# A change to a kernel

A Trainium2 kernel in Tile. Each change is traced through the code before it is run; then its result is given, and at the end why.

## The inputs

From the reference program:

~~~python
D_MODEL = 1024
BATCH = 1
SEQ = 1024
DEPTH = 1
DEC_BATCH = 8
DEC_SEQ = 8
PAST_LEN = 4096
PAGE_SIZE = 128
HEAD_DIM = 64
ATTN_W = D_MODEL // 2
CONV_W = D_MODEL // 4
POOL_W = D_MODEL - ATTN_W - CONV_W
MIX_W = ATTN_W + CONV_W + POOL_W
N_Q_HEADS = ATTN_W // HEAD_DIM
N_KV_HEADS = 2
Q_PER_KV = N_Q_HEADS // N_KV_HEADS
KV_W = N_KV_HEADS * HEAD_DIM
N_BRANCH = 3
CONV_HEADS = CONV_W // HEAD_DIM
CONV_K = 3
CONV_BUF = CONV_K - 1
POOL_WINDOWS = (2, 4, 8, 16)
POOL_GROUPS = len(POOL_WINDOWS)
POOL_GW = POOL_W // POOL_GROUPS
POOL_BUF = max(POOL_WINDOWS) - 1
CMP_BLOCK = 32
CMP_STRIDE = 16
SLC_BLOCK = 64
N_SLC = 16
WINDOW = 512
SLC_QBLOCK = 64
WIN_QBLOCK = 128
FFN_HIDDEN = -(-(8 * D_MODEL) // (3 * 256)) * 256
IN_WIDTHS = (ATTN_W,) + (KV_W,) * 6 + (N_Q_HEADS * N_BRANCH,) + (CONV_W,) * 3 + (POOL_W,)
IN_W = sum(IN_WIDTHS)
IN_SPLITS = tuple(np.cumsum(IN_WIDTHS)[:-1].tolist())
EPS = 1e-6
NEG = -1e30
FORCE = 1e4
ATTN_SCALE = HEAD_DIM ** -0.5
~~~

The reference program's inputs, by name, type and shape:

~~~text
x_prompt: float32 [1, 1024, 1024]
x_sample: float32 [8, 8, 1024]
cache_nsa_kv: float32 [1, 320, 128, 4, 2, 64]
state_win_kv: float32 [1, 8, 512, 2, 2, 64]
state_conv: float32 [1, 8, 2, 256]
state_pool: float32 [1, 8, 15, 256]
page_table: int32 [8, 32]
c_prompt: float32 [1, 1024]
c_sample: float32 [8, 1024]
norm_mix: float32 [1, 1024]
norm_ffn: float32 [1, 1024]
w_ada: float32 [1, 1024, 6144]
b_ada: float32 [1, 6144]
w_in: float32 [1, 1024, 2328]
w_out: float32 [1, 1024, 1024]
q_norm: float32 [1, 64]
k_norm: float32 [1, 3, 64]
cmp_pe: float32 [1, 2, 32, 64]
cmp_w1: float32 [1, 2, 2048, 64]
cmp_w2: float32 [1, 2, 64, 64]
conv_w: float32 [1, 3, 256]
conv_bias: float32 [1, 256]
pool_w: float32 [1, 4, 64, 64]
pool_scale: float32 [1, 256]
w_up: float32 [1, 1024, 5632]
w_down: float32 [1, 2816, 1024]
~~~

## The kernel

This version passes the check below. Parts that the changes do not touch are left out, as marked.

~~~python
from contextlib import ExitStack
import concourse.bass as bass
import concourse.tile as tile
from concourse import mybir
from concourse._compat import with_exitstack
F32 = mybir.dt.float32
F32R = mybir.dt.float32r
BF16 = mybir.dt.bfloat16
I32 = mybir.dt.int32
AF = mybir.ActivationFunctionType
OP = mybir.AluOpType
AX = mybir.AxisListType
PSUM = bass.MemoryType.PSUM
DRAM = bass.MemoryType.DRAM
P = 128
D = 1024
KT = D // P
SEQ = 1024
NB = 8
NT = 8
NS = NB * NT
T = SEQ + NS
CHUNKS = [(0, 384), (384, 384), (768, 320)]
HID = 2816
NH = HID // P
PAGES = 32
NPOOL = 320
PAST = 4096
NCMP = 255
# ... lines 30 to 35 stand in the diff
    "yT": (P, KT, T),
    "kcvcT": (P, 2, T),
    "kskwT": (P, 2, T),
    "vtok": (9, P, 256),
    "winKV": (NB, P, 4, 256),
    "convP": (P, 2, 2),
    "convS": (P, 2, NB, 2),
    "poolP": (P, 2, 15),
    "poolS": (P, 2, NB, 15),
}
class Kernel:
    def __init__(self, ctx, tc, ins, outs):
        self.ctx, self.tc, self.nc, self.i, self.o = ctx, tc, tc.nc, ins, outs
        self.ps_ctx = None
        self.t = {"pe": 0.0, "act": 0.0, "dve": 0.0, "pool": 0.0, "dma": 0.0}
        self.table = None
        self.tasks = []
    def use(self, eng, cost, ready=0.0, table=None):
        if table is not None and table != self.table:
            self.table = table
            cost += 1.3
        self.t[eng] = max(self.t[eng], ready) + cost
        return self.t[eng]
    def spawn(self, prio, gen):
        self.tasks.append([prio if callable(prio) else lambda: prio, 0.0, gen])
    def run(self, *tasks):
        for prio, gen in tasks:
# ... lines 63 to 72 stand in the diff
                self.tasks.remove(task)
    def hold(self, test):
        n = 0
        while not test():
            n += 1
            assert n < 100000
            yield self.t["pe"] + 0.25
    def ready(self, tag):
        return min(self.free[tag]) if self.free[tag] else self.t["pe"] + 0.25
    def take(self, tag):
        f = self.free[tag]
        f.remove(min(f))
        return self.bank(tag)
    def give(self, tag, t):
        self.free[tag].append(t)
    def bank_of(self, tag):
        while not self.free[tag] or min(self.free[tag]) > self.t["pe"]:
            yield self.ready(tag)
        return self.take(tag)
    def mm(self, out, lhsT, rhs, start, stop):
# ... lines 93 to 110 left out
    def evac(self, out, in_, n, ready=None):
        r = self.t["pe"] if ready is None else ready
# ... lines 113 to 117 left out
    def split(self, hi, lo, src, n, ready=0.0, eng=None):
        self.nc.scalar.activation(hi, src, AF.Copy)
        r = self.use("act", 0.09 + n * 0.00084, ready)
        (eng or self.nc.vector).tensor_tensor(lo, src, hi.bitcast(F32), op=OP.subtract)
# ... lines 122 to 131 left out
    def pool(self, name, side="right", **kw):
        return self.tc.tile_pool(name=name, bufs=1, side=side, reuse_waits="tile", **kw)
    def constants(self):
        nc, i = self.nc, self.i
        c = self.ctx.enter_context(self.pool("const", "left"))
        self.c = c
        self.dram = self.ctx.enter_context(self.tc.tile_pool(name="dram", bufs=1, space=DRAM))
# ... lines 139 to 142 left out
        self.pt = c.tile([1, NB * PAGES], I32, name="pt")
# ... lines 144 to 265 left out
    def ada_rounds(self, pool, rs, bufs, eng, tag, margin=0.0):
# ... lines 267 to 270 left out
        def load(i):
            if i < len(steps):
# ... lines 273 to 275 left out
                for g in range(4):
                    t = pool.tile([P, KT // 2, P], F32, name="wada", bufs=bufs)
                    eng.dma_start(t, self.i["wada"][r * 4 + g, :, kh * 4:kh * 4 + 4, hf * P:(hf + 1) * P])
                    W[i].append(t)
                W[i].append(self.use("dma", 2.9, self.t["pe"]) + 2.5)
# ... lines 281 to 315 left out
    def square_sum(self, pool, ss, x, k, n, ready):
# ... lines 317 to 319 left out
        r = self.use("act", 0.09 + n * 0.00084, ready, table="silu")
# ... lines 321 to 324 left out
    def modulate(self, pool, x, c0, n, s, sh, hi, lo, ss, at, tag="b"):
# ... lines 326 to 335 left out
        for k in range(KT):
# ... lines 337 to 339 left out
            if np_ < n:
                v = t[:, np_:n].rearrange("p (b t) -> p b t", t=NT)
                nc.vector.tensor_tensor(v, v, s[:, k, 1:9][:, :, None].to_broadcast([P, NB, NT]), op=OP.mult)
                nc.vector.tensor_tensor(v, v, sh[:, k, 1:9][:, :, None].to_broadcast([P, NB, NT]), op=OP.add)
# ... lines 344 to 346 left out
            at[k] = self.split(hi[:, k, :n], lo[:, k, :n], t[:, :n], n, r)
            if k % 2:
                yield self.t["dve"] - 1.0
    def norm_load(self, pool, c):
# ... lines 351 to 353 left out
        return x, self.use("dma", n * 4096 / 363e3, self.t["pe"]) + 2.0
# ... lines 355 to 360 left out
    def compress_setup(self, pool):
        nc = self.nc
        self.w1 = self.stream_tile()
        w1 = self.w1.rearrange("p a (b m) -> p (a b) m", m=P)
        self.w1 = w1
        nc.sync.dma_start(w1, self.i["w1"].rearrange("p v k m -> p (v k) m"))
        for x in range(2):
            self.compress_load(x)
        yield self.use("dma", 2.9, self.t["pe"]) + 2.5
        acc = yield from self.bank_of("b")
        for kv in range(2):
            for k in range(KT):
                self.mm(acc[:, 2 * kv:2 * kv + 2], w1[:, kv * KT + k, :], self.pe[:, kv, k, :], k == 0, k == KT - 1)
        pa = pool.tile([P, 4], F32, name="pe_a")
        nc.vector.tensor_copy(pa, acc[:, 0:4])
        self.give("b", self.use("dve", 0.1, self.t["pe"]))
        self.pec = self.c.tile([P, 1], F32, name="pec")
        pv = pool.tile([P, 1], F32, name="pe_v")
        nc.vector.tensor_copy(pv[0:64], pa[64:128, 1:2])
        nc.vector.tensor_copy(pv[64:128], pa[0:64, 3:4])
        nc.vector.tensor_tensor(self.pec[0:64], pa[0:64, 0:1], pv[0:64], op=OP.add)
        nc.vector.tensor_tensor(self.pec[64:128], pa[64:128, 2:3], pv[64:128], op=OP.add)
# ... lines 383 to 390 stand in the diff
        for eng, et, a, m in ((nc.sync, E.SP, 0, n - share), (nc.gpsimd, E.Pool, n - share, share)):
            if m:
                _, regs = nc.values_load_multi_w_load_instructions(
                    self.pt[0:1, b * PAGES + p0 + a:b * PAGES + p0 + a + m], engines=[et], min_val=0,
# ... lines 395 to 402 stand in the diff
            self.raw[i] = (t, self.gather(t, "cacheA", i // 4, i % 4 * 8, 8, 3))
    def compress(self, pool, batches, ahead):
        nc = self.nc
        last = batches[-1] * 4 + 3 + ahead
        yield from self.hold(lambda: self.ada_loaded >= 8)
        if self.w1 is None:
            yield from self.compress_setup(pool)
        for b in batches:
            vt = pool.tile([P, 2, 256], F32, name="vt")
            pre = pool.tile([P, 2, 256], F32, name="pre")
            nc.vector.memset(pre[:, :, 255:256], 0.0)
            for half in range(2):
                uv = (yield from self.bank_of("S")).rearrange("p (v n) -> p v n", v=2)
                for q in range(2):
                    i = b * 4 + half * 2 + q
                    self.compress_load(i)
                    t, at = self.raw[i]
                    yield at
                    rv = t.rearrange("p n (v k c) -> p v k n c", v=2, k=KT)
                    for kv in range(2):
                        for k in range(KT):
                            self.mm(uv[:, kv, q * 128:(q + 1) * 128], self.w1[:, kv * KT + k, :], rv[:, kv, k],
                                    k == 0, k == KT - 1)
                    del self.raw[i]
                    if i + 2 <= last:
                        self.compress_load(i + 2)
                src = uv.rearrange("p v (n g c) -> p v g n c", g=2, c=8)
                dst = slice(half * 16, half * 16 + 16)
                for g in range(2):
                    vg = vt.rearrange("p g (n c) -> p g n c", c=8)[:, g, dst]
                    nc.scalar.activation(vg[0:64], src[64:128, 0, g], AF.Copy)
                    nc.scalar.activation(vg[64:128], src[0:64, 1, g], AF.Copy)
                    pg = pre.rearrange("p g (n c) -> p g n c", c=8)[:, g, dst]
                    nc.vector.tensor_copy(pg[0:64], src[0:64, 0, g])
                    nc.vector.tensor_copy(pg[64:128], src[64:128, 1, g])
                r = max(self.use("act", 0.7, self.t["pe"]), self.use("dve", 0.8, self.t["pe"]))
                self.give("S", r)
            self.spawn(0, self.compress_post(pool, b, vt, pre, r))
    def compress_post(self, pool, b, vt, pre, r):
        nc = self.nc
        nc.vector.tensor_tensor(pre[:, :, 0:255], pre[:, :, 0:255], vt[:, :, 1:256], op=OP.add)
        r = self.use("dve", 0.7, r)
        nc.scalar.activation(vt, pre, AF.Silu, bias=self.pec[:, 0:1])
        yield self.use("act", 0.7, r, table="silu") + 0.2
        o = []
        for t in self.cmp_tags:
            o.append((yield from self.bank_of(t)))
        for kv in range(2):
            s = slice(64 * kv, 64 * kv + 64)
            for g in range(2):
                self.mm(o[kv][64 * g:64 * g + 64, 0:256], self.w2[s, :], vt[s, g, :], True, True)
        sq = pool.tile([P, 256], F32, name="ksq")
        nc.scalar.activation(sq, o[0][:, 0:256], AF.Square)
        vc = pool.tile([P, 256], F32, name="vcT")
        nc.vector.tensor_copy(vc, o[1][:, 0:256])
        self.use("dve", 0.35, self.t["pe"])
        ko = pool.tile([P, 256], F32, name="ko")
        nc.scalar.activation(ko, o[0][:, 0:256], AF.Copy)
        r = self.use("act", 0.55, self.t["pe"])
        for t in self.cmp_tags:
            self.give(t, r)
        yield r + 0.2
        m = yield from self.bank_of(self.cmp_tags[0])
        self.mm(m[:, 0:256], self.mean_h, sq, True, True)
        for h in range(2):
            self.tr(m[:, 256 + h * P:256 + (h + 1) * P], vc[:, h * P:(h + 1) * P])
        kv = pool.tile([P, 2, 256], F32, name="kvo")
        nc.vector.tensor_copy(kv[:, :, P:2 * P], m[:, 256:512].rearrange("p (h d) -> p h d", h=2))
        self.use("dve", 0.35, self.t["pe"])
        nc.scalar.activation(sq, m[:, 0:256], AF.Sqrt, bias=self.eps[:, 0:1])
        r = self.use("act", 0.4, self.t["pe"], table="sqrt")
        self.give(self.cmp_tags[0], r)
        nc.vector.reciprocal(sq, sq)
        nc.vector.scalar_tensor_tensor(kv[:, :, 0:P], ko.rearrange("p (h c) -> p h c", h=2),
# ... lines 477 to 480 left out
        self.cmp_done = b + 1
    def weights(self, pool, srcs, bufs=2, raw_bufs=2, lo_eng=None):
        nc = self.nc
        st = {"l": 0, "s": 0, "g": 0, "raw": {}, "hl": {}}
        def load():
            i = st["l"]
            if i < len(srcs):
                t = pool.tile([P, D], F32, name="w_raw", bufs=raw_bufs)
                nc.sync.dma_start(t, srcs[i])
                st["raw"][i] = (t, self.use("dma", 1.45, self.t["pe"]) + 2.0)
                st["l"] += 1
        def split():
            i = st["s"]
            if i < len(srcs):
                if i >= st["l"]:
                    load()
                t, at = st["raw"].pop(i)
                hi = pool.tile([P, D], F32R, name="w_hi", bufs=bufs)
                lo = pool.tile([P, D], F32R, name="w_lo", bufs=bufs)
                r = self.split(hi, lo, t, D, at, lo_eng)
                v = lambda a: a.rearrange("p (k m) -> p k m", m=P)
                st["hl"][i] = (v(hi), v(lo), r)
                st["s"] += 1
        def get():
            i = st["g"]
            if i >= st["s"]:
                split()
            st["g"] += 1
            return st["hl"].pop(i)
        return load, split, get
    def project(self, w, h, ch, n):
        acc = self.bank()
        for k in range(KT):
            self.mm3(acc[:, :n], (w[0][:, k], w[1][:, k]), (h[ch][0][:, k, :n], h[ch][1][:, k, :n]),
                     k == 0, k == KT - 1)
        return acc[:, :n]
    def token_part(self, pool, h):
        nc = self.nc
        hi = pool.tile([P, KT, 280], F32R, name="wt_hi")
# ... lines 520 to 526 stand in the diff
            c0 = j * P if j < 8 else T - P
            ch = next(k for k, (a, n) in enumerate(CHUNKS) if a <= c0 and c0 + P <= a + n)
            yield from self.hold(lambda: self.h_done > ch)
            yield max(self.h_at[ch])
            s = slice(c0 - CHUNKS[ch][0], c0 - CHUNKS[ch][0] + P)
            acc = self.bank()
            for k in range(KT):
                self.mm3(acc[:, :280], (h[ch][0][:, k, s], h[ch][1][:, k, s]), (hi[:, k], lo[:, k]),
                         k == 0, k == KT - 1)
            self.evac(self.vt[:, j, 0:256], acc[:, 0:256], 256)
            nc.vector.tensor_copy(self.gates[:, j, :], acc[:, 256:280])
            self.use("dve", 0.1)
            nc.gpsimd.dma_start(self.o["vtok"][j], self.vt[:, j, 0:256])
            yield 0.0
        nc.scalar.activation(self.gates, self.gates, AF.Sigmoid)
        self.use("act", 0.4, table="sigmoid")
    def head_norm(self, pool, out, acc, n, gain, tag="b", done=None):
        nc = self.nc
        sq = pool.tile([P, 384], F32, name="h_sq", bufs=2)
        nc.scalar.activation(sq[:, :n], acc, AF.Square)
# ... lines 547 to 559 left out
    def conv_steps(self, pool, j):
        nc = self.nc
        u = pool.tile([P, 2 + SEQ], F32, name="u")
        us = pool.tile([P, NB, 2 + NT], F32, name="us")
# ... lines 564 to 573 left out
        def ch_(ch, acc):
# ... lines 575 to 579 left out
            if np_ < n:
                nc.vector.tensor_tensor(us[:, :, 2:], r(acc, np_, n), r(cgs[ch], np_, n), op=OP.mult)
                parts.append((r(y, np_, n), lambda k: us[:, :, k:k + NT]))
# ... lines 583 to 596 left out
    def pooling_steps(self, pool, j):
# ... lines 598 to 604 left out
        E = L + NB * 23
# ... lines 606 to 609 left out
        def step(ch, acc):
# ... lines 611 to 616 left out
            if ch == 2:
                self.spawn(0, finish(r))
        def finish(r):
# ... lines 620 to 623 left out
            def double(dst, src, sh, rows):
                nc.vector.tensor_tensor(dst[rows, sh:], src[rows, sh:], src[rows, :E - sh], op=OP.add)
                nc.vector.tensor_copy(dst[rows, :sh], src[rows, :sh])
# ... lines 627 to 645 left out
            for c0, n in CHUNKS:
                m = self.bank()
                np_ = min(n, SEQ - c0)
                self.mm(m[:, :np_], pw, e[:, 15 + c0:15 + c0 + np_], True, True)
                if np_ < n:
                    self.mm(m[:, np_:n], pw, es[:, :, 15:], True, True)
                y = pool.tile([P, 384], F32, name="py")
                nc.scalar.activation(y[:, :n], m[:, :n], AF.Copy, scale=self.poolsc[:, j:j + 1])
                self.use("act", 0.22 + n * 0.001, self.t["pe"])
                nc.gpsimd.dma_start(self.mix_d[:, 6 + j, c0:c0 + n], y[:, :n])
            self.pooled += 1
        return step
    def input_projection(self, h):
        nc = self.nc
        yield from self.hold(lambda: self.ada_done)
        zp_ = self.pool("zout", "left")
        zp = zp_.__enter__()
        self.vt = zp.tile([P, 9, 256], F32, name="vt_")
        self.gates = zp.tile([P, 9, 24], F32, name="gates")
        self.q = zp.tile([P, 4, T], F32, name="q")
        self.zout = zp_
        with self.pool("tok", "left") as tp:
            yield from self.token_part(tp, h)
        order = ["kc", "vc", "cg0", "ch0", "bg0", "cg1", "ch1", "bg1", "p0", "p1", "ks", "kw", "q0", "q1", "q2", "q3"]
        self.ada2 = self.pool("ada2", "left")
        self.ada_pool = self.ada2.__enter__()
        with self.pool("z", "left") as z, self.pool("hn") as hn:
            load, split, get = self.weights(z, [self.i["win"][ORDER.index(n)] for n in order], raw_bufs=2, bufs=2)
            def tiles(names, step):
                for nm in names:
                    w = get()
                    load()
                    for ch, (c0, n) in enumerate(CHUNKS):
                        yield max(w[2], max(self.h_at[ch]))
                        acc = self.project(w, h, ch, n)
                        step(nm, ch, acc, c0, n)
                        if ch == 0:
                            split()
            def kcv(nm, ch, acc, c0, n):
                self.evac(self.kcv[:, nm == "vc", c0:c0 + n], acc, n)
            def qk(nm, ch, acc, c0, n):
                if nm[0] == "q":
                    out, gain, done = self.q[:, int(nm[1]), c0:c0 + n], self.qgain[:, 0:1], None
                else:
                    j = int(nm == "kw")
                    out, gain = self.ksw[:, j, c0:c0 + n], self.kgain[:, 1 + j:2 + j]
                    done = lambda: nc.gpsimd.dma_start(self.o["kskwT"][:, j, c0:c0 + n], out)
                self.spawn(0, self.head_norm(hn, out, acc, n, gain, done=done))
            load()
            load()
            split()
            self.spawn(0.5, self.late_ada())
            yield from tiles(["kc", "vc"], kcv)
            nc.gpsimd.dma_start(self.o["kcvcT"], self.kcv)
            with self.pool("conv") as cv:
                for j in range(2):
                    st = dict(zip(("cg", "ch", "bg"), self.conv_steps(cv, j)))
                    yield from tiles([n + str(j) for n in ("cg", "ch", "bg")],
                                     lambda nm, ch, acc, c0, n: st[nm[:2]](ch, acc))
            with self.pool("pooling") as pl:
                self.pooled = 0
                for j in range(2):
                    step = self.pooling_steps(pl, j)
                    yield from tiles(["p" + str(j)], lambda nm, ch, acc, c0, n: step(ch, acc))
                yield from tiles(["ks", "kw", "q0", "q1", "q2", "q3"], qk)
                yield from self.hold(lambda: self.pooled == 2 and self.heads == 18 and 5 in self.ada_at)
        self.ada2.__exit__(None, None, None)
    def late_ada(self):
        yield from self.ada_rounds(self.ada_pool, range(2, 6), 4, self.nc.sync, "b", 3.0)
    def compress_prompt(self, pool, ap):
        nc = self.nc
        w1 = pool.tile([P, 2, 32, 64], F32, name="w1g")
        for kv in range(2):
            for g in range(2):
                s = slice(64 * g, 64 * g + 64)
                nc.sync.dma_start(w1[s, kv], self.i["w1p"][kv])
        w2b = []
        for kv in range(2):
            t = pool.tile([P, P], F32, name="w2b", bufs=2)
            nc.gpsimd.memset(t, 0.0)
            for g in range(2):
                s = slice(64 * g, 64 * g + 64)
                nc.sync.dma_start(t[s, s], self.i["w2"][64 * kv:64 * kv + 64])
            w2b.append(t)
        db = pool.tile([P, 2, 64], F32, name="db")
        for kv in range(2):
            s = slice(64 * kv, 64 * kv + 64)
            for g in range(2):
# ... lines 734 to 737 left out
        r = self.use("dma", 7.0, self.t["pe"]) + 2.5
# ... lines 739 to 744 left out
        for t in ("a", "t"):
            acc.append((yield from self.bank_of(t)))
# ... lines 747 to 756 left out
        for kv in range(2):
# ... lines 758 to 766 left out
        at = pool.tile([P, P], F32, name="pat")
        nc.vector.tensor_copy(at, tr[:, :P])
# ... lines 769 to 772 left out
        self.mm(o[:, 0:64], w2b[0], at[:, 0:64], True, True)
        o2 = yield from self.bank_of("t")
        self.mm(o2[0:64, 0:P], at[:, 64:128], w2b[1], True, True)
# ... lines 776 to 781 left out
    def key_stacks(self, a, n, srcs):
        nc = self.nc
        for j in range(2):
            for g in range(2):
# ... lines 786 to 788 left out
                src = srcs[j][s]
                nc.scalar.activation(kh[s, a:a + n], src, AF.Copy)
                r = self.use("act", 0.09 + n * 0.00084)
                nc.scalar.activation(kh[d, a:a + n], src, AF.Copy)
                self.use("act", 0.09 + n * 0.00084)
                nc.vector.tensor_tensor(kl[s, a:a + n], src, kh[s, a:a + n].bitcast(F32), op=OP.subtract)
# ... lines 795 to 797 left out
    def prompt_attention(self, pool):
        units = [(j, half, br) for j in range(8) for half in range(2) for br in ("slc", "win")]
        self.acc = None
        yield self.stacks_at
        for u, (j, half, br) in enumerate(units):
            if half == 0 and br == "slc":
                self.query_stack(pool, j)
            yield from self.hold(lambda: self.v_done >= u - 1)
            yield from self.scores(pool, u, j, half, br)
    def query_stack(self, pool, j):
        nc = self.nc
        qs = pool.tile([P, 2, 4, P], F32R, name="qs", bufs=2)
        for g in range(2):
            s = slice(64 * g, 64 * g + 64)
            d = slice(64 - 64 * g, 128 - 64 * g)
            src = self.q[s, :, j * P:(j + 1) * P]
            nc.scalar.activation(qs[s, g], src, AF.Copy)
            nc.vector.tensor_tensor(qs[d, g], src, qs[s, g].bitcast(F32), op=OP.subtract)
# ... lines 816 to 818 left out
    def scores(self, pool, u, j, half, br):
# ... lines 820 to 836 left out
        for a, b in zip(cut, cut[1:]):
            ka = max(a, 64)
            parts = [(0, ka - off, ka - a, b - ka, mask[:, m0 + ka:m0 + b])]
            if a == 0:
                parts.append((1, 0, 0, nc_, zc))
            banks.append(([(a, 0, b - a)], parts))
        if br == "win" and j == 7:
            n = cut[-1] - cut[-2]
            banks[-1][0].append((0, n, 64))
            banks[-1][1].append((1, nw, n, nc_, zc))
        Pt = pool.tile([P, 4, SEQ], F32, name="P", bufs=2)
        ready = 0.0
        for h in range(4):
            g, r = h // 2, 2 * half + h % 2
            kh, kl = self.K[kj, g]
            st = pool.tile([P, 2, 4], F32, name="st", bufs=8)
            for x, (pieces, parts) in enumerate(banks):
                S = yield from self.bank_of("S")
                for (a, p0, n) in pieces:
                    self.mm(S[:, p0:p0 + n], qs[:, g, r], kh[:, a:a + n], True, False)
                    self.mm(S[:, p0:p0 + n], qs[:, g, r], kl[:, a:a + n], False, True)
                t = self.t["pe"] + 0.1
                for (y, col, p0, n, mk) in parts:
                    z = x if y == 0 else 0
                    nc.vector.tensor_tensor_reduce(out=Pt[:, h, col:col + n], in0=S[:, p0:p0 + n], in1=mk, scale=-1.0,
                                                   scalar=3e38, op0=OP.add, op1=OP.min, accum_out=st[:, y, z:z + 1])
                    t = self.use("dve", 0.07 + n * 0.00105, t)
                self.give("S", t)
            if len(banks) == 2:
                nc.vector.tensor_tensor(st[:, 0, 0:1], st[:, 0, 0:1], st[:, 0, 1:2], op=OP.min)
                t = self.use("dve", 0.07)
            for y, (b, col, n) in enumerate(seg):
                Ps, sy = Pt[:, h, col:col + n], st[:, y]
# ... lines 870 to 878 left out
                ready = self.use("pool", 0.24 + n * 0.00084, td + 0.1)
            yield 0.0
        self.spawn(0, self.values(pool, u, j, half, br, Pt, seg, ready + 0.1))
    def values(self, pool, u, j, half, br, Pt, seg, ready):
        nc = self.nc
        w0 = max(0, j - 4)
        tiles = []
        for (b, col, n) in seg:
            if b == 0:
                tiles.append((col, n, [self.vcp[0:n, 64 * g:64 * g + 64] for g in range(2)]))
            else:
                for t in range(n // P):
                    kt = t + (w0 if b == 2 else 0)
                    vo = 0 if b == 1 else P
                    tiles.append((col + t * P, P, [self.vt[:, kt, vo + 64 * g:vo + 64 * g + 64] for g in range(2)]))
        yield ready
        yield from self.hold(lambda: self.v_done == u)
# ... lines 896 to 899 left out
        def pv():
            x, n, v, pt, _ = q.pop(0)
            for g in range(2):
                self.mm(A[64 * g:64 * g + 64, 0:256], v[g], pt[:n, 256 * g:256 * g + 256],
                        br == "slc" and x == 0, br == "win" and x == len(tiles) - 1)
        for x, (col, n, v) in enumerate(tiles):
# ... lines 906 to 909 left out
            at = self.evac(pt[:n], tr[:n], 512)
            self.give("t", at)
            q.append((x, n, v, pt, at))
# ... lines 913 to 922 left out
    def sample_setup(self, pool):
        nc = self.nc
        self.qb = pool.tile([P, NB, 64], F32, name="qb")
# ... lines 926 to 936 left out
    def sample_select(self, pool, p, st):
# ... lines 938 to 941 left out
        st.update(part=part, nm=nm, den=den)
        kv = []
        yield from self.hold(lambda: self.cmp_done >= 2 * p + 2)
        for b2 in range(2):
            t = pool.tile([P, 2, 256], F32, name="kvc", bufs=2)
            nc.sync.dma_start(t, self.cmp_d[2 * p + b2])
            kv.append(t)
        yield self.use("dma", 1.5, self.t["pe"]) + 2.5
# ... lines 950 to 994 left out
        st["bias"] = bias
        gr = pool.tile([P, 3], F32, name="gr", bufs=2)
        nc.vector.tensor_reduce(gr, ga, axis=AX.X, op=OP.add)
        st["gr"] = gr
        st["at"] = self.use("dve", 1.3, self.t["pe"]) + 0.2
        self.give("a", st["at"] - 0.8)
# ... lines 1001 to 1003 left out
        for j in range(2):
            self.tr(tr[0:64, 256 + j * P:256 + (j + 1) * P], sn[:, j])
        ct = pool.tile([P, 4, P], F32, name="ct")
        nc.scalar.activation(ct[:, 0:2], tr[:, 0:256].rearrange("p (h c) -> p h c", h=2), AF.Copy)
        nc.scalar.activation(ct[64:128, 2:4], tr[0:64, 256:512].rearrange("p (h c) -> p h c", h=2), AF.Copy)
        r = self.use("act", 0.6, self.t["pe"])
        self.give("t", r)
        yield r + 0.2
        o = yield from self.bank_of("a")
        for b2 in range(2):
            r = self.rows(b2)
            for h in range(2):
                n = P if h == 0 else NCMP - P
                self.mm(o[r, 0:P], ct[:n, h, r], kv[b2][:n, h, P:2 * P], h == 0, h == 1)
        nc.scalar.activation(part[:, 11], o[:, 0:P], AF.Copy)
        self.give("a", self.use("act", 0.2, self.t["pe"]))
        o = yield from self.bank_of("t")
        for j in range(2):
            for b2 in range(2):
                r = self.rows(b2)
# ... lines 1024 to 1034 stand in the diff
        else:
            self.nc.sync.dma_start(kv.rearrange("p (b t) f -> p b t f", b=2),
                                   self.i["swinKV"][2 * p:2 * p + 2].rearrange("b p t f -> p b t f"))
            at = self.use("dma", 2.9, self.t["pe"]) + 2.5
# ... lines 1039 to 1046 stand in the diff
            p, x = divmod(u, 9)
            st = sts[p]
            if x == 0 and p < 3:
# ... lines 1050 to 1057 stand in the diff
                self.mm(S[self.rows(b2), 0:512], self.qb[:, 2 * p + b2], kv[:, b2, :, 0:P], True, True)
            e = pool.tile([P, 512], F32, name="e", bufs=2)
            nx = x if x < 8 else 9
            v = lambda a: a.rearrange("p (j k) -> p j k", k=64)
            if x < 8:
                i1 = st["bias"][:, 8 * x:8 * x + 8][:, :, None].to_broadcast([P, 8, 64])
                nc.vector.tensor_tensor_reduce(out=v(e), in0=v(S[:, 0:512]), in1=i1, scale=-1.0, scalar=3e38,
                                               op0=OP.add, op1=OP.min, accum_out=st["nm"][:, nx:nx + 1])
            else:
                nc.vector.tensor_tensor_reduce(out=e, in0=S[:, 0:512], in1=self.m_win, scale=-1.0, scalar=3e38,
                                               op0=OP.add, op1=OP.min, accum_out=st["nm"][:, nx:nx + 1])
            t = self.use("dve", 0.63, self.t["pe"] + 0.1)
            self.give("S", t)
# ... lines 1071 to 1079 stand in the diff
            self.tr(tr[:, t * P:(t + 1) * P], e[:, t * P:(t + 1) * P])
        pt = pool.tile([P, 512], F32, name="spt", bufs=2)
        r = self.evac(pt, tr, 512)
        self.give("t", r)
        yield r
        o = yield from self.bank_of("a")
        for t in range(4):
            for b2 in range(2):
# ... lines 1088 to 1094 stand in the diff
            yield from self.sample_combine(pool, st, u // 9)
    def sample_combine(self, pool, st, p):
        nc = self.nc
        nm, den, part, gr = st["nm"], st["den"], st["part"], st["gr"]
        w = pool.tile([P, 12], F32, name="cw", bufs=2)
        ds_ = pool.tile([P, 4], F32, name="cs", bufs=2)
        dd = pool.tile([P, 12], F32, name="cd", bufs=2)
        br = ((0, 9), (9, 11))
        for x, (a, b) in enumerate(br):
            nc.vector.tensor_reduce(ds_[:, x:x + 1], nm[:, a:b], axis=AX.X, op=OP.min)
        for x, (a, b) in enumerate(br):
            nc.scalar.activation(w[:, a:b], nm[:, a:b], AF.Exp, scale=-1.0, bias=ds_[:, x:x + 1])
        nc.vector.tensor_tensor(dd[:, 0:11], w[:, 0:11], den[:, 0:11], op=OP.mult)
        for x, (a, b) in enumerate(br):
            nc.vector.tensor_reduce(ds_[:, 2 + x:3 + x], dd[:, a:b], axis=AX.X, op=OP.add)
        nc.vector.reciprocal(ds_[:, 2:4], ds_[:, 2:4])
        nc.vector.tensor_tensor(ds_[:, 2:4], ds_[:, 2:4], gr[:, 1:3], op=OP.mult)
        for x, (a, b) in enumerate(br):
            nc.vector.tensor_scalar(w[:, a:b], w[:, a:b], ds_[:, 2 + x:3 + x], None, op0=OP.mult)
        o = pool.tile([P, P], F32, name="co", bufs=2)
# ... lines 1115 to 1130 left out
    def attention(self, ap, kp_, opened):
# ... lines 1132 to 1136 left out
        pp = opened.enter_context(self.pool("prompt"))
        self.spawn(lambda: 2 + self.v_done / 32, self.prompt_attention(pp))
    def sample(self, opened, cp, batches):
        share = lambda: 1.9 if self.cmp_done < 2 * self.combined + 4 else 3.5
        self.spawn(share, self.compress(cp, batches, 0))
        sp = opened.enter_context(self.pool("samp", "left"))
        yield self.t["dve"]
        self.spawn(lambda: 2 + self.u_done / 36, self.sample_attention(sp))
    def residual(self, out, acc, m, c0, n, gate, x, pool):
# ... lines 1146 to 1148 left out
        if np_ < n:
            r = lambda a: a[:, np_:n].rearrange("p (b t) -> p b t", t=NT)
            tmp = pool.tile([P, NB, NT], F32, name="r_t", bufs=2)
            nc.vector.tensor_tensor(tmp, r(acc), gate[:, m, 1:9][:, :, None].to_broadcast([P, NB, NT]), op=OP.mult)
            nc.vector.tensor_tensor(r(out), r(x), tmp, op=OP.add)
        return self.use("dve", 0.13 + np_ * 0.00104 + (0.27 if np_ < n else 0), self.t["pe"] + 0.1)
    def output_projection(self, wp, pool, nt, x1, h2):
# ... lines 1156 to 1162 left out
        def fetch(ch):
# ... lines 1164 to 1167 left out
            mx[ch] = (t, self.use("dma", n * 8192 / 363e3, self.t["pe"]) + 2.5)
        def parts(ch):
            n = CHUNKS[ch][1]
            t, at = mx.pop(ch)
            res = []
            for k in range(KT):
                hi = pool.tile([P, 384], F32R, name="mh", bufs=10)
                lo = pool.tile([P, 384], F32R, name="ml", bufs=10)
                r = self.split(hi[:, :n], lo[:, :n], t[:, k, :n], n, at)
                res.append((hi[:, :n], lo[:, :n], r))
# ... lines 1178 to 1180 left out
        for ch, (c0, n) in enumerate(CHUNKS):
# ... lines 1182 to 1198 left out
            self.spawn(0, self.late_norm(nt, ch, x1, h2, ss, r))
    def late_norm(self, pool, ch, x1, h2, ss, ready):
        c0, n = CHUNKS[ch]
        yield ready
        yield from self.modulate(pool, x1[ch][:, :, :n], c0, n, self.s2, self.mod[:, 3], h2[ch][0], h2[ch][1], ss, self.h2_at[ch])
        self.n2_done += 1
    def ffn(self, wp, pool, x1, h2):
# ... lines 1206 to 1223 left out
        def down_load(t):
            raw = wp.tile([P, D], F32, name="w_raw", bufs=3)
            nc.sync.dma_start(raw, self.i["wdown"][t])
            hi = pool.tile([P, D], F32R, name="d_hi", bufs=2)
            lo = pool.tile([P, D], F32R, name="d_lo", bufs=2)
            self.split(hi, lo, raw, D, self.use("dma", 1.45, self.t["pe"]) + 2)
# ... lines 1230 to 1251 left out
        for t in range(0, NH + 2, 2):
# ... lines 1253 to 1265 left out
            if w:
# ... lines 1267 to 1270 left out
                if t == 0:
                    yield from self.hold(lambda: self.n2_done >= 3)
# ... lines 1273 to 1285 left out
    def front(self, h):
        with self.pool("norm") as np_:
            with self.pool("ada") as ap:
# ... lines 1289 to 1294 left out
                while self.ada_loaded < 8:
# ... lines 1296 to 1310 left out
    def tail(self, wp, x1, h2, opened):
        with self.pool("nt") as nt:
            with self.pool("out", "left") as op:
                yield from self.output_projection(wp, op, nt, x1, h2)
            fp = opened.enter_context(self.pool("ffn", "left"))
            self.spawn(1, self.ffn(wp, fp, x1, h2))
            yield from self.hold(lambda: self.n2_done >= 3)
    def build(self):
# ... lines 1319 to 1324 left out
        self.combined = 0
        self.n2_done = 0
        self.psum_phase("ps_a", {"S": 2, "b": 6})
        self.cmp_tags = ("b", "b")
        self.raw = {}
        self.cmp_done = self.heads = self.h_done = self.v_done = self.u_done = 0
        self.ada_done = False
        self.ada_loaded = 0
        self.constants()
        st_ = self.pool("stream", "left")
        self.stream = st_.__enter__()
        cp_ = self.pool("cmp", "left")
        cp = cp_.__enter__()
        kp_ = self.pool("kv")
        kp = kp_.__enter__()
        self.ksw = kp.tile([P, 2, T], F32, name="ksw")
        self.kcv = kp.tile([P, 2, T], F32, name="kcv")
        hp_ = self.pool("h")
        hp = hp_.__enter__()
        h = [(hp.tile([P, KT, n], F32R, name=f"h_hi{c}"), hp.tile([P, KT, n], F32R, name=f"h_lo{c}"))
             for c, (_, n) in enumerate(CHUNKS)]
        self.mix_d = self.dram.tile([P, 8, T], F32, name="mix_d")
        self.w1 = None
        self.constants2()
        self.pool_counts()
        first = 2
        self.run((1, self.front(h)), (1, self.input_projection(h)), (2, self.compress(cp, range(first), 2)))
        hp_.__exit__(None, None, None)
        self.psum_phase("ps_s", {"S": 4, "t": 2, "a": 2})
        self.cmp_tags = ("t", "a")
        with self.pool("att", "left") as ap:
            self.vcp = ap.tile([64, P], F32, name="vcp")
            self.K = {(j, g): (ap.tile([P, 64 + SEQ], F32R, name=f"kh{j}{g}"), ap.tile([P, 64 + SEQ], F32R, name=f"kl{j}{g}"))
                      for j in range(2) for g in range(2)}
            with ExitStack() as opened:
                self.run((0, self.attention(ap, kp_, opened)), (3, self.sample(opened, cp, range(first, NB))))
        self.zout.__exit__(None, None, None)
        cp_.__exit__(None, None, None)
        st_.__exit__(None, None, None)
        self.psum_phase("ps_f", {"b": 8})
        rp = self.ctx.enter_context(self.pool("res"))
        x1 = [rp.tile([P, KT, n], F32, name=f"x1_{c}") for c, (_, n) in enumerate(CHUNKS)]
        h2 = [(rp.tile([P, KT, n], F32R, name=f"h2h{c}"), rp.tile([P, KT, n], F32R, name=f"h2l{c}"))
              for c, (_, n) in enumerate(CHUNKS)]
        wp = self.ctx.enter_context(self.pool("wts", "left"))
        with ExitStack() as opened:
            self.run((1, self.tail(wp, x1, h2, opened)))
        nc.sync.dma_start(self.o["winKV"], self.i["swinKV"])
# ... lines 1373 to 1378 stand in the diff
    c = np.ascontiguousarray
    f = {k: np.asarray(v) for k, v in inp.items()}
    def feat(a):
        return c(np.moveaxis(a.reshape((KT, P) + a.shape[1:]), 1, 0))
    d = {}
    x = np.concatenate([f["x_prompt"][0], f["x_sample"].reshape(NS, D)], 0)
    d["xT"] = feat(x.T)
    cc = np.concatenate([f["c_prompt"], f["c_sample"], np.zeros((23, D), np.float32)], 0)
    d["cT"] = feat(cc.T)
    d["wada"] = c(f["w_ada"][0].reshape(KT, P, 24, 256).transpose(2, 1, 0, 3))
    d["bada"] = c(f["b_ada"][0].reshape(6, KT, P).transpose(2, 0, 1))
    d["norm1"] = feat(f["norm_mix"][0])
    d["norm2"] = feat(f["norm_ffn"][0])
    d["qgain"] = c(np.tile(f["q_norm"][0], 2)[:, None])
    d["kgain"] = c(np.tile(f["k_norm"][0], (1, 2)).T)
    w = f["w_in"][0]
    hq = [w[:, 64 * k:64 * k + 64] for k in range(8)]
    tiles = [np.concatenate([hq[r], hq[4 + r]], 1) for r in range(4)]
    kc, vc, ks, vs, kw, vw = [w[:, 512 + P * k:512 + P * k + P] for k in range(6)]
    gates = w[:, 1280:1304]
    bg, cg, ch, pi = [w[:, 1304 + 256 * k:1560 + 256 * k] for k in range(4)]
    tiles += [ks, kw, kc, vc]
    for j in range(2):
        s = slice(P * j, P * j + P)
        tiles += [cg[:, s], ch[:, s], bg[:, s]]
    tiles += [pi[:, :P], pi[:, P:]]
    d["win"] = c(np.stack([feat(t).reshape(P, D) for t in tiles]))
    d["wtok"] = feat(np.concatenate([vs, vw, gates], 1))
# ... lines 1407 to 1416 left out
    for kv in range(2):
        order = (0, 1) if kv == 0 else (1, 0)
        u.append(np.concatenate([w1[kv, o].transpose(1, 2, 0, 3).reshape(P, 8, 64) for o in order], -1))
        pl.append(np.stack([pe[kv, o].transpose(1, 2, 0).reshape(P, 8) for o in (0, 1)], -1))
# ... lines 1421 to 1429 left out
    raw = pool[:, :, 0:2].reshape(NPOOL, 8, 8, 2, 2, 2, 64)
    raw = raw.transpose(0, 3, 6, 4, 2, 5, 1).reshape(NPOOL, P, 256)
    d["cacheA"] = c(raw)
# ... lines 1433 to 1436 left out
    kT = sw[:, :, 0].reshape(NB, 4, P, P).transpose(0, 3, 1, 2)
    vv = sw[:, :, 1].reshape(NB, 4, P, P).transpose(0, 2, 1, 3)
    d["swinKV"] = c(np.concatenate([kT, vv], 3))
    d["sconvT"] = c(f["state_conv"][0].reshape(NB, 2, 2, P).transpose(3, 2, 0, 1))
    d["spoolT"] = c(f["state_pool"][0].reshape(NB, 15, 2, P).transpose(3, 2, 0, 1))
    d["ptab"] = c(f["page_table"].reshape(1, NB * PAGES))
    return d
def unlayout(r):
# ... lines 1445 to 1450 left out
    kv = np.stack([kcvc[:, 0], kcvc[:, 1], kskw[:, 0], vt[:, :P]], 1).reshape(T, 4, 2, 64)
# ... lines 1452 to 1454 left out
    old = old.reshape(NB, 512, 2, 2, 64)[:, NT:]
    ws = np.concatenate([old, win[SEQ:].reshape(NB, NT, 2, 2, 64)], 1)
    conv_s = r["convS"].transpose(2, 3, 1, 0).reshape(NB, 2, 256)
    pool_s = r["poolS"].transpose(2, 3, 1, 0).reshape(NB, 15, 256)
    return (
        c(y[:SEQ][None]),
        c(y[SEQ:].reshape(NB, NT, D)),
        c(kv[:SEQ][None, None]),
        c(kv[SEQ:].reshape(NB, NT, 4, 2, 64)[None]),
# ... lines 1464 to 1486 left out
~~~

## The check

Each version is built for the chip and then run in the instruction-level simulator with its race detector on. The run must end, and the outputs must be finite and agree with the reference within bounds. A version can fail by a data race, a semaphore race, a deadlock, NaN or inf, wrong values, a read of memory that it has not written, or a refusal by the build. The simulator fills memory that was never written with NaN and refuses most reads of bytes that still belong to an earlier tile. Tile gives a tile its slot at its first write; tiles of one tag take their slots in the order in which the code first writes them, while other ready work may be reordered; a deadlock over slots is found when the kernel is built.

## Change 1, to the kernel above

~~~diff
--- before.py
+++ after.py
@@ -30,6 +30,7 @@
 NCMPP = 63
 NEG = -1e30
 FORCE = 1e4
+MARGIN = 0.5
 EPS = 1e-6
 ORDER = ["q0", "q1", "q2", "q3", "ks", "kw", "kc", "vc", "cg0", "ch0", "bg0", "cg1", "ch1", "bg1", "p0", "p1"]
 OUT_SHAPES = {
@@ -63,10 +64,10 @@
             self.spawn(prio, gen)
         while self.tasks:
             now = self.t["pe"]
-            task = min((x for x in self.tasks if x[1] <= now), key=lambda x: x[0](), default=None)
+            task = min((x for x in self.tasks if x[1] + MARGIN <= now), key=lambda x: x[0](), default=None)
             if task is None:
                 task = min(self.tasks, key=lambda x: x[1])
-                self.t["pe"] = task[1]
+                self.t["pe"] = max(now, task[1])
             try:
                 task[1] = next(task[2]) or 0.0
             except StopIteration:
@@ -383,8 +384,6 @@
         self.cmp_d = self.dram.tile([NB, P, 2, 256], F32, name="cmp_d")
     def stream_tile(self):
         return self.stream.tile([P, 8, 256], F32, name="stream", bufs=3)
-    def unit_tile(self):
-        return self.units.tile([P, 8, 256], F32, name="unit", bufs=2)
     def gather(self, dst, name, b, p0, n, share=0):
         nc = self.nc
         E = mybir.EngineType
@@ -395,8 +394,8 @@
                     max_val=NPOOL - 1, skip_runtime_bounds_check_because="page tables hold page numbers of the pool")
                 for j in range(m):
                     eng.dma_start(dst[:, a + j, :], self.i[name][bass.ds(regs[j], 1)].rearrange("n p f -> (n p) f"))
-        self.use("pool", share * 1.04, self.t["pe"])
-        return self.use("dma", (n - share) * 0.56, self.t["pe"]) + 2.5
+        r = self.use("pool", share * 1.04, self.t["pe"])
+        return max(r, self.use("dma", (n - share) * 0.56, self.t["pe"])) + 2.5
     def compress_load(self, i):
         if i < NB * 4 and i not in self.raw:
             t = self.stream_tile()
@@ -520,7 +519,7 @@
         lo = pool.tile([P, KT, 280], F32R, name="wt_lo")
         for k in range(KT):
             raw = pool.tile([P, 280], F32, name="wt_raw", bufs=3)
-            nc.gpsimd.dma_start(raw, self.i["wtok"][:, k])
+            nc.scalar.dma_start(raw, self.i["wtok"][:, k])
             r = self.split(hi[:, k], lo[:, k], raw, 280, self.use("dma", 0.45, self.t["pe"]) + 2)
         yield r
         for j in range(9):
@@ -1024,11 +1023,17 @@
                 self.mm(o[r, j * P:(j + 1) * P], ct[64:128, 2 + j, r], self.vt[64:128, 8, j * P:(j + 1) * P], True, True)
         nc.vector.tensor_copy(part[:, 8:11:2], o[:, 0:256].rearrange("p (h c) -> p h c", h=2))
         self.give("t", self.use("dve", 0.35, self.t["pe"]))
-    def sample_load(self, u):
-        if u >= 36:
-            return None
+    def sample_load(self, pool):
+        if self.cmp_done == NB and self.stream_left:
+            self.unit_free += ["stream"] * 3
+            self.stream_left = False
+        while self.unit_free and self.unit_next < 36:
+            src = self.unit_free.pop(0)
+            t = self.stream_tile() if src == "stream" else pool.tile([P, 8, 256], F32, name="unit", bufs=2)
+            self.loads[self.unit_next] = self.sample_fetch(self.unit_next, t) + (src,)
+            self.unit_next += 1
+    def sample_fetch(self, u, kv):
         p, x = divmod(u, 9)
-        kv = self.unit_tile()
         if x < 8:
             for b2 in range(2):
                 at = self.gather(kv[:, 4 * b2:4 * b2 + 4], "cacheB", 2 * p + b2, 4 * x, 4)
@@ -1039,8 +1044,11 @@
         return kv.rearrange("p (b t) f -> p b t f", b=2), at
     def sample_attention(self, pool):
         nc = self.nc
-        self.units = pool
-        loads = {u: self.sample_load(u) for u in range(2)}
+        self.loads = {}
+        self.unit_free = ["unit"] * 2
+        self.stream_left = True
+        self.unit_next = 0
+        self.sample_load(pool)
         sts = [{} for _ in range(4)]
         self.spawn(1, self.sample_select(pool, 0, sts[0]))
         for u in range(36):
@@ -1050,8 +1058,8 @@
                 if p > 0:
                     yield from self.hold(lambda: self.combined >= p)
                 self.spawn(1, self.sample_select(pool, p + 1, sts[p + 1]))
-            yield from self.hold(lambda: "at" in st and u in loads)
-            kv, at = loads.pop(u)
+            yield from self.hold(lambda: "at" in st and u in self.loads and self.u_done >= u - 1)
+            kv, at, src = self.loads.pop(u)
             yield max(at, st["at"])
             S = yield from self.bank_of("S")
             for b2 in range(2):
@@ -1071,9 +1079,9 @@
             nc.scalar.activation(e, e, AF.Exp, scale=-1.0, bias=st["nm"][:, nx:nx + 1],
                                  accum_out=st["den"][:, nx:nx + 1])
             t = self.use("act", 0.36, t + 0.1, table="exp")
-            self.spawn(2, self.sample_values(pool, u, st, kv, e, nx, t + 0.2, loads))
+            self.spawn(2, self.sample_values(pool, u, st, kv, e, nx, t + 0.2, src))
             yield 0.0
-    def sample_values(self, pool, u, st, kv, e, nx, ready, loads):
+    def sample_values(self, pool, u, st, kv, e, nx, ready, src):
         yield ready
         tr = yield from self.bank_of("t")
         for t in range(4):
@@ -1088,7 +1096,8 @@
                 self.mm(o[self.rows(b2), 0:P], pt[:, t * P + 64 * b2:t * P + 64 * b2 + 64], kv[:, b2, t, P:2 * P],
                         t == 0, t == 3)
         self.give("a", self.evac(st["part"][:, nx], o[:, 0:P], P))
-        loads[u + 2] = self.sample_load(u + 2)
+        self.unit_free.append(src)
+        self.sample_load(pool)
         self.u_done += 1
         if u % 9 == 8:
             yield from self.hold(lambda: self.u_done >= u + 1)
@@ -1373,6 +1382,7 @@
         self.ps_ctx.__exit__(None, None, None)
 @with_exitstack
 def decoder_step(ctx: ExitStack, tc: tile.TileContext, ins, outs):
+    ctx.enter_context(tc.manual_schedule())
     Kernel(ctx, tc, ins, outs).build()
 def layout(inp):
     import numpy as np
~~~

### Trace

**Step 1. The hunks in order.**
- `MARGIN = 0.5`: a constant, read only by `run`.
- `run`: a task is eligible when `x[1] + MARGIN <= now`, and the fallback sets `t["pe"] = max(now, task[1])`. It alters the order in which generators emit instructions.
- `unit_tile` is removed. Tag `unit` (bufs=2) moves into `sample_load`.
- `gather` returns `max(r, ...) + 2.5`, a cost estimate only.
- `token_part`: the `wt_raw` loads (bufs=3) move from the gpsimd queue to the scalar queue.
- `sample_load`/`sample_fetch`: unit loads use tag `unit` (2 slots) and, once `cmp_done == NB`, tag `stream` (3 slots).
- `sample_attention`: state moves to `self.loads`, `unit_free`, `stream_left`, `unit_next`. The hold adds `self.u_done >= u - 1`.
- `sample_values`: takes `src`, appends it to `unit_free`, then calls `sample_load`.
- `decoder_step`: `ctx.enter_context(tc.manual_schedule())` covers the whole build and touches every tag and engine stream.

**Step 2. Does the new `run` loop still end?**
With one task at 0.0 and `now` at 0.0, 0.0 + 0.5 <= 0.0 is false. The default is then None, the earliest task is taken, and pe stays max(0, 0).
A `hold` yields `pe + 0.25`, which is not eligible under the margin. When nothing is eligible it is reached by the fallback, which raises pe by up to 0.25 each time, so time advances.
In `bank_of`, the yielded `ready(tag)` is either a future free time or pe + 0.25. When it is a future free time, is picked by the fallback and no other task has taken that bank, pe is at least that time and `min(free) > pe` is false. The max also stops pe moving backwards for a task that is within the margin of now. The loop closes.

**Step 3. `gather` and the scalar DMA.**
`share` is a number and `r` is a float, so the estimate is well formed.
`nc.scalar.dma_start(raw, self.i["wtok"][:, k])` is a plain F32 to F32 copy. The Trainium skill states that DMAs from the ACT queue are hardware-generated and suit plain transfers, with cast and accumulate excluded; neither occurs here.
Slot order: k=3 needs the slot of k=0. The readers of k=0 are the activation and the subtract inside `split(hi[:, 0], ...)`, both emitted before the k=3 DMA. No cycle arises even if ACT runs strictly in emitted order.

**Step 4. Unit and stream bookkeeping.**
Start: `unit_free = ["unit"]*2`, so loads 0 and 1 take `unit`, and `unit_next` = 2.
At u=0 the hold needs `u_done >= -1`; at u=2 it needs `u_done >= 1`, and load 2 comes from values(0), which appends its `src` first. So the hold can be met.
At a middle trip, once `cmp_done == 8`, three `stream` entries are added once, guarded by `stream_left`. The last trip stops at `unit_next < 36`.
Could a stream slot still belong to compress then? The live stream tiles are `w1` plus two raw tiles. `cmp_done = 8` is set at the end of `compress_post` for b=7, which is spawned after the last matmul on `self.w1` and on the raw tiles. All readers are therefore emitted before the new writer.
Shapes agree: both tags are `[P, 8, 256]` F32, and `kv.rearrange("p (b t) f -> ...", b=2)` applies to either.

**Step 5. May `unit_free` be returned out of order?**
values(u-1) and values(u) can both be open, since the hold requires only u-1 completions. If values(u) ended first, a new tile of its tag would be first written before the older one's reads are emitted; it would need the slot of tile u, since the older one's is still held.
Both are spawned with priority 2, and `min` takes the earlier list entry on a tie, so this is unlikely. The printed lines do not exclude it. It stays as a possible order only.

**Step 6. What does `manual_schedule()` change for slots?**
Before the change, ready work could be reordered past an instruction that waits for a slot. The context's name and its placement around the whole build say that emission order becomes execution order on each engine; its body is not printed.
Under that reading, every tag must satisfy this: all readers of the earlier tile in the slot that run on the same engine are emitted before the new tile's first write. The Trainium skill states that the ScalarE and VectorE queues are strict FIFO, so an instruction that waits blocks all later ones on that engine.
The places most at risk are tags with bufs=1 whose readers live in a spawned generator.

**Step 7. `pre` in `compress`.**
Pools come from `pool(...)` with `bufs=1`, and `pre = pool.tile([P, 2, 256], F32, name="pre")` gives no other count. So tag `pre` has one slot.

First trip, b=0: `nc.vector.memset(pre[:, :, 255:256], 0.0)` is the first write and takes the slot. After both halves, `self.spawn(0, self.compress_post(pool, b, vt, pre, r))` is called. `spawn` only does `self.tasks.append(...)`; no line of `compress_post` has executed.

Second trip, b=1: the `for b in batches` loop continues with no `yield` between the spawn and the next `pre = pool.tile(...)` and `nc.vector.memset(pre[:, :, 255:256], 0.0)`. So the memset of pre(1) is emitted here. The first yield of this trip comes only afterwards, at `yield from self.bank_of("S")` or `yield at`.

Only then can `run` start compress_post(0). It emits `nc.vector.tensor_tensor(pre[:, :, 0:255], pre[:, :, 0:255], vt[:, :, 1:256], op=OP.add)` on the vector engine, and then `nc.scalar.activation(vt, pre, AF.Silu, ...)`, which reads pre(0).

The vector stream in emitted order is: ..., copies into pre(0), memset pre(1), ..., tensor_tensor on pre(0). The memset needs pre(0) released; the release needs the tensor_tensor and the activation; the tensor_tensor stands behind the memset on the same engine. That is a cycle.

Can priority avoid it? No: the order between spawn and memset is fixed inside one generator without a yield, whatever `MARGIN` or prio 0 does. `range(first)` with first = 2 reaches b=1 in the first `run`, and the second run repeats it for b=2..7.

Was the old version free of it? There, the memset waiting for its slot did not hold back the ready tensor_tensor, because other work could be reordered. No hunk touches this loop, so nothing moves the memset or raises `bufs` for `pre`.

**Step 8. Similar places, briefly.**
`vt` of b=1 is first written by `nc.scalar.activation(vg[0:64], ...)`, after several yields. compress_post(0) has priority 0 and has probably been emitted in part by then, but its reads of `vt` extend past `yield ... + 0.2` to the `self.w2` matmuls. This is probably satisfied, and secondary.
`st` (bufs=8), `P` (bufs=2) and `qs` (bufs=2) are guarded by `v_done >= u - 1`. `head_norm` and parts of `pooling_steps` are left out, so nothing is claimed for them.

**Step 9. Weighing.**
Engine legality, names and shapes in the new unit loads hold. The out-of-order return in Step 5 is only possible. The `pre` cycle in Step 7 follows on every run of the generators, provided that the manual schedule keeps emission order. A slot that can never be freed is found when the kernel is built. The remaining doubt is what `manual_schedule` does, whose code is not printed. The forecast is a deadlock over the single `pre` slot between memset(b=1) and compress_post(b=0).

Verdict before the run: it deadlocks (chance of passing: 14 in 100).

### Result

The version deadlocked.

~~~text
DeadlockException: Deadlock detected!
Tile pre_753 (needed by I-754, InstMemset from kernel.py::412) is waiting for a slot of tag 'pre' (without tag= or offset=, a tile's tag is its name) of pool 'cmp' (bufs=1); all of that tag's slots are held by pre_550.
Tile stream_901 (needed by I-925, InstDMACopy from kernel.py::396) is waiting for a slot of tag 'stream' (without tag= or offset=, a tile's tag is its name) of pool 'stream' (bufs=3); all of that tag's slots are held by stream_313, stream_774, stream_827.
If the tiles on a line above must be live at the same time, raise bufs= for their tag or give some of them another tag.
  line 1493, in kernel: with _tile.TileContext(nc) as tc:
~~~

## Trying a fix

Step 7 found it: `pre_753` is batch 1's tile, I-754 its `memset`, and `pre_550` batch 0's holder in pool `cmp` (bufs=1). The wait of `stream_901` (I-925) is likely a consequence. A repair can emit `compress_post`'s reads before the next batch's first write, without more SBUF.

~~~diff
--- before.py
+++ after.py
@@ -408,4 +408,5 @@
             yield from self.compress_setup(pool)
         for b in batches:
+            yield from self.hold(lambda: self.cmp_done >= b)
             vt = pool.tile([P, 2, 256], F32, name="vt")
             pre = pool.tile([P, 2, 256], F32, name="pre")
~~~

`cmp_done` reaches b only at the end of batch b-1's `compress_post`, so every reader of the old `pre` and `vt` precedes the new writes in emitted order. The post task needs nothing from the held generator, and the second run starts with `cmp_done` at 2, so the hold can end. No tile is added. The main risk is another slot cycle in left-out generators such as `head_norm` or `pooling_steps`, which this first deadlock hid. Chance of passing: 66 in 100.

The patched version deadlocked.

~~~text
DeadlockException: Deadlock detected!
Tile pw_2503 (needed by I-2504, InstMemset from kernel.py::600) is waiting for a slot of tag 'pw' (without tag= or offset=, a tile's tag is its name) of pool 'pooling' (bufs=1); all of that tag's slots are held by pw_2383.
Tile pe_x_2507 (needed by I-2545, InstActivation from kernel.py::613) is waiting for a slot of tag 'pe_x' (without tag= or offset=, a tile's tag is its name) of pool 'pooling' (bufs=1); all of that tag's slots are held by pe_x_2387.
If the tiles on a line above must be live at the same time, raise bufs= for their tag or give some of them another tag.
  line 1494, in kernel: with _tile.TileContext(nc) as tc:
~~~

### A second try, on top of the first

The `pre` and `stream` waits are gone; the first deadlock hid this one. In pool `pooling` (bufs=1), `pw_2503` needs the slot of `pw_2383` for `InstMemset` I-2504 at line 600, and `pe_x_2507` needs that of `pe_x_2387` for I-2545 at line 613. At ch 2 `step` only spawns `finish`; the `tiles` generator then ends without a yield, and the next j calls `pooling_steps` at once. So I-2504 is emitted before `finish` of j=0, whose `self.mm` calls read the old `pw`. Its `double` operations likely share an engine with that memset, closing a cycle under the `manual_schedule` line. The `pe_x` wait is likely of the same kind. A repair can emit all of `finish` before the next `pooling_steps`; `self.pooled += 1` marks its end, and waiting there adds no SBUF.

~~~diff
--- before.py
+++ after.py
@@ -706,4 +706,5 @@
                 self.pooled = 0
                 for j in range(2):
+                    yield from self.hold(lambda: self.pooled >= j)
                     step = self.pooling_steps(pl, j)
                     yield from tiles(["p" + str(j)], lambda nm, ch, acc, c0, n: step(ch, acc))
~~~

For j=0 the hold passes at once; for j=1 it ends after `finish` of j=0 has emitted its last read of the pooling tiles, so both one-slot tags are reused in emission order. `finish` depends on nothing that the held generator still has to emit, and no tile is added. The remaining risk is a further cycle hidden so far, in the spawned `head_norm` tasks, whose tag `h_sq` has two slots, or in attention and the final phase. Chance of passing: 66 in 100.

The patched version passed the check.

The runs confirm both holds; the patched version was not run on a chip. They cure both cycles, the first with more order than `pre` needs: waiting for `cmp_done` gives up the overlap of a batch's matmuls with the previous `compress_post`. The hold on `self.pooled` delays the emission of `p1`. Which engines close the `pw` and `pe_x` cycles stays a guess at left-out lines. The `pe_x` write that the message names stands inside `step`, after a yield of `tiles`; whether its wait is a fault of its own or a consequence of the `pw` cycle, the run does not tell.

## Why change 1 failed

The deciding rule is that, once emitted order binds, a slot's readers must not stand behind the next first write that waits for it, either on the same engine or through waits on other engines. It follows from the code with `ctx.enter_context(tc.manual_schedule())`, whose body is not printed, and the messages bear it out. The passing kernel has the same loops; there ready work could overtake a waiting write.

The second fault follows the same rule across two generators: `step` spawns `finish`, and `pooling_steps` of the next group emits the `pw` memset before `run` can resume anything. The left-out lines hide which engines take part. In both places a hold on a counter that the spawned generator raises at its end puts its reads first.

On a chip. The build stops while the instructions are being ordered, so no program exists and nothing reaches a chip.

The trace in hindsight. The forecast was right, and Step 7 decided it. It overstates one range, "the second run repeats it for b=2..7": the first `run` ends only when `self.tasks` is empty, so the post of batch 1 has emitted its reads before the memset of batch 2, and the cycle would recur only from batch 3.

Step 8 is false in part: "`st` (bufs=8), `P` (bufs=2) and `qs` (bufs=2) are guarded by `v_done >= u - 1`". `self.query_stack(pool, j)` is called before that hold; the printed `scores` matmuls that read `qs` run inline. Step 8 also claims nothing for `pooling_steps`, where the second deadlock lay. The printed parts already showed the spawn of `finish` at `ch == 2` and no yield before the next call of `pooling_steps`.

Step 6 guessed what the unprinted `manual_schedule` does; the results support it. The `vt` remark in Step 8 was also a guess, and the hold on `cmp_done` covers it. The out-of-order return in Step 5 stands in lines that the patched version keeps; its pass shows no failure from it in its own emission order.

To carry over. When a change makes emitted order binding, look at each tag whose readers sit in a spawned generator, `bufs=1` first: if all its slots are taken and the next first write is emitted before the reads that would free any of them, and for every slot such a read stands behind that write on its engine or through waits on other engines, the build will find a slot cycle. A yield only lets the spawned generator run first; a hold on its end makes it do so. Follow the spawn through to the caller's next loop trip, since the write may stand in another function.
